# Two-layer decoder: RWKV and GLA mixer, attention, gated feed-forward

A Trainium2 kernel in Tile, and a series of changes to it. Each change is traced through the code, then its result is given.

The tokens are split into a first part of 448 (`NA`) and a second part of 640 (`NB`), and each layer runs projection, layer norm and a gated feed-forward on both parts, with activations and weights kept as float32r high and low pieces. Matmuls accumulate in PSUM banks drawn by `bank()`; the Vector and Activation engines evacuate them, the Pool engine helps to combine the results in SBUF, and DRAM buffers carry data between phases. `ffn` is a Python generator, so its 22 steps for the first part can be traced between attention heads and between the output tiles of `proj`, while in the last layer `s_ffn` handles the second part with a Strassen-like scheme of seven products. Tagged pools give each tile one of `bufs` slots at its first write and free it after its last traced access; dependencies traced in code order supply the waits that the data needs.

## The inputs

The reference program's inputs, by name, type and shape:

~~~text
x_prompt: float32 [1, 1024, 1024]
x_sample: float32 [1, 64, 1024]
state_a_wkv: float32 [1, 1, 8, 64, 64]
state_a_shift: float32 [1, 1, 1792]
state_b_gla: float32 [1, 1, 4, 64, 128]
cache_c_k: float32 [1, 1, 16, 128, 64]
cache_c_v: float32 [1, 1, 16, 128, 64]
w_in_mix: float32 [1, 1024, 3344]
a_mu: float32 [1, 1792]
a_w0: float32 [1, 512]
a_w2: float32 [1, 64, 512]
a_a0: float32 [1, 512]
a_a2: float32 [1, 64, 512]
a_g2: float32 [1, 128, 512]
a_k_k: float32 [1, 512]
a_k_a: float32 [1, 512]
a_r_k: float32 [1, 8, 64]
a_ln_w: float32 [1, 512]
a_ln_b: float32 [1, 512]
b_alpha_up: float32 [1, 16, 256]
b_alpha_bias: float32 [1, 256]
b_norm_w: float32 [1, 128]
w_out_mix: float32 [1, 1024, 1024]
c_w_qkv: float32 [1, 1024, 3072]
c_rel_bias: float32 [1, 16, 257]
c_w_o: float32 [1, 1024, 1024]
ln1_w: float32 [2, 1024]
ln1_b: float32 [2, 1024]
ln2_w: float32 [2, 1024]
ln2_b: float32 [2, 1024]
ffn_w_in: float32 [2, 1024, 5632]
ffn_w_out: float32 [2, 2816, 1024]
~~~

## The kernel

This version passes the check below. Parts that the changes do not touch are left out, as marked.

~~~python
from contextlib import ExitStack
from types import SimpleNamespace
import numpy as np
import concourse.bass as bass
import concourse.tile as tile
from concourse import mybir
F32 = mybir.dt.float32
F32R = mybir.dt.float32r
U8 = mybir.dt.uint8
AF = mybir.ActivationFunctionType
ALU = mybir.AluOpType
PS = bass.MemoryType.PSUM
DR = bass.MemoryType.DRAM
D = 1024
PA = 384
NA, NB = PA + 64, 1024 - PA
NM = max(NA, NB)
SMP = PA
HID = 2816
NHT = HID // 128
ALPHA = 4.0 ** 0.25
CW = -float(np.exp(-0.5))
NEG = -1e30
QH = (slice(0, 64), slice(64, 128))
MST = 128 * 128 + 128
SST = 8 * (16 * 64 + 16)
VO = {}
# ... lines 28 to 32 left out
NVEC = _o
def make_consts():
# ... lines 35 to 43 left out
    def bdm(m):
        return (m[:, None, :] & blk[:, :, None]).reshape(128, 128).astype(f)
# ... lines 46 to 50 left out
    def lev(w):
        r, q = t[:, None], s[None, :]
        return (r // w == q // w) & (r % w >= w // 2) & (q % w < w // 2)
    def levt(w):
        return np.concatenate([lev(w)[:64].T] * 2, 0)
    c["u8"] = np.concatenate([lev(32), levt(32), levt(64)], 1).astype(f)
    c["eye16"] = np.tile(np.eye(16, dtype=f).reshape(1, 256), (16, 1))
# ... lines 58 to 68 left out
class Kern:
# ... lines 70 to 76 left out
    def load_w(self, src, shape):
        nc = self.nc
        raw = self.wp.tile(shape, F32, tag="wr", name="wr", bufs=2)
        self.last_w = nc.sync.dma_start(raw, src).ins
        hi = self.wp.tile(shape, F32R, tag="wh", name="wh", bufs=self.WB)
        lo = self.wp.tile(shape, F32R, tag="wl", name="wl", bufs=self.WB)
# ... lines 83 to 90 left out
        return hi, lo
    def split(self, hi, lo, src, eng=None):
        self.A.copy(hi, src)
        (eng or self.V).tensor_tensor(lo, src, hi.bitcast(F32), op=ALU.subtract)
# ... lines 95 to 113 left out
    def bank(self):
        self.bcount += 1
        if self.gp2 and self.bcount % 8 > 2:
            return self.gp2.tile([128, 512], F32, tag="g2", name="gps", bufs=5)
        return self.gp.tile([128, 512], F32, tag="g", name="gps", bufs=3)
    def banks(self, hf):
        if hf == 0:
            return [(self.bank()[:, :NA], 0, NA)]
        return [(self.bank()[:, : NB // 2], o, NB // 2) for o in (0, NB // 2)]
    def setup(self):
        nc, tc, ctx = self.nc, self.tc, self.ctx
        self.WB = 4
        self.N = (NA, NB)
        self.gp = ctx.enter_context(tc.tile_pool(name="gp", bufs=3, space=PS))
        self.dp = ctx.enter_context(tc.tile_pool(name="dp", bufs=1, space=DR))
        self.cp = ctx.enter_context(tc.tile_pool(name="cp", bufs=1))
        self.xp = ctx.enter_context(tc.tile_pool(name="xp", bufs=1))
        self.wp = ctx.enter_context(tc.tile_pool(name="wp", bufs=2))
        self.xt = [self.xt_tiles(self.xp, 0), None]
        self.ident = self.cp.tile([128, 128], F32, name="ident")
        self.mhalf = self.cp.tile([128, 1], F32, name="mhalf")
        self.G.memset(self.mhalf, -0.5)
        self.one = self.cp.tile([128, 1], F32, name="one")
        self.G.memset(self.one, 1.0)
        d = lambda n, s, t=F32: self.dp.tile(s, t, name=n, tag=n)
        self.rkv_d = d("rkv_d", [3, 4, 128, NA + NB])
        self.xg_d = d("xg_d", [2, 128, NA + NB])
        self.rs_d = d("rs_d", [8, NA + NB])
        self.qkl_d = d("qkl_d", [3, 2, 128, NA + NB])
        self.gv_d = d("gv_d", [NA + NB, 512])
        self.sg_d = d("sg_d", [4, 128, NA + NB])
        self.x_d = d("x_d", [NA + NB, D])
        self.qd = d("qd", [2, D, NA + NB])
        self.kd = d("kd", [2, D, 1216])
        self.vd = d("vd", [1216, 2 * D])
        self.NSL, self.slot = 4, 0
        self.l_d = d("l_d", [self.NSL, 2 * MST])
        self.t_d = d("t_d", [self.NSL, 2 * MST])
        self.s_d = d("s_d", [self.NSL, 2 * SST])
        self.yg_d = d("yg_d", [8, 128, NM])
        self.og_d = d("og_d", [8, 128, NB])
        self.bias_d = d("bias_d", [16, 128, 384])
        self.brow_d = d("brow_d", [16, 384])
        self.base = (0, NA)
    def xt_tiles(self, pool, hf):
        n = (NA, NB)[hf]
        hi = pool.tile([128, 8, n], F32R, name=f"xh{hf}", tag=f"xh{hf}")
        lo = pool.tile([128, 8, n], F32R, name=f"xl{hf}", tag=f"xl{hf}")
        return SimpleNamespace(hi=hi, lo=lo, h=lambda kt: hi[:, kt, :], l=lambda kt: lo[:, kt, :])
    def xt_tiles_in(self, pool, m):
        hi = pool.tile([128, m, NB], F32R, name="xeh", tag="xeh")
        lo = pool.tile([128, m, NB], F32R, name="xel", tag="xel")
        a = self.xt[0]
        def tile_of(e, x):
            f = x.rearrange("p k t -> p (k t)")
            return lambda kt: e[:, kt, :] if kt < m else f[:, NB * (kt - m) : NB * (kt - m + 1)]
        return SimpleNamespace(h=tile_of(hi, a.hi), l=tile_of(lo, a.lo))
    def load_xt(self, hf, src=None, kts=range(8), cols=None, pool=None):
        x, cs = self.xt[hf], cols or slice(0, self.N[hf])
        n = cs.stop - cs.start
        for kt in kts:
            raw = pool.tile([128, n], F32, tag="yr", name="yraw", bufs=8) if pool else self.wp.tile([128, n], F32, tag="wr", name="xraw", bufs=2)
# ... lines 176 to 178 left out
    def mixer_consts(self, pool, tmp):
        nc, V = self.nc, self.V
        def ld(n, src, shape, dt=F32):
            t = pool.tile(shape, dt, name=n, tag=n)
            (nc.sync if n == "vec" else nc.sync).dma_start(t, src)
            setattr(self, n, t)
            return t
# ... lines 186 to 188 left out
        def mk(n, src, s, b):
            t = pool.tile([128, src.shape[1]], F32, name=n, tag=n)
            V.tensor_scalar(t, src, s, b, op0=ALU.mult, op1=ALU.add)
            setattr(self, n, t)
# ... lines 193 to 199 left out
        self.shA = pool.tile([128, 14], F32, name="shA", tag="shA")
        self.shS = pool.tile([128, 14], F32, name="shS", tag="shS")
        self.shP = pool.tile([128, 14], F32, name="shP", tag="shP")
# ... lines 203 to 205 left out
        self.u8 = pool.tile([128, 192], U8, name="u8", tag="u8")
        raw = tmp.tile([128, NM], F32, tag="sq", name="u8raw", bufs=3)[:, :192]
        nc.sync.dma_start(raw, self.a["c_u8"])
        V.tensor_copy(self.u8, raw)
        z = tmp.tile([128, NM], F32, tag="sq", name="zero", bufs=3)[:, :256]
# ... lines 211 to 218 left out
    def shift_evac(self, hf, ct, segs, pool):
        V, A, n = self.V, self.A, self.N[hf]
        t1 = pool.tile([128, NM], F32, tag="t1", name="t1", bufs=2)
        xs = pool.tile([128, NM], F32, tag="xs", name="xs", bufs=2)
# ... lines 223 to 225 left out
        def mix(c0, w, prev):
            V.scalar_tensor_tensor(xs[:, c0 : c0 + w], prev, mu, t1[:, c0 : c0 + w], op0=ALU.mult, op1=ALU.add)
# ... lines 228 to 242 left out
    def inproj_rwkv(self, hf, pool, w0={}):
        nc, V, A, G, T = self.nc, self.V, self.A, self.G, self.T
        n, c0 = self.N[hf], self.base[hf]
        for ct in (4, 5, 6, 7, 12, 13, 0, 8, 1, 9, 2, 10, 3, 11):
# ... lines 247 to 250 left out
            if ct < 12:
                which, p = ct // 4, ct % 4
                nc.sync.dma_start(self.rkv_d[which, p, :, c0 : c0 + n], xs)
                if which == 1:
                    sq = pool.tile([128, NM], F32, tag="sq", name="sq", bufs=3)
                    A.activation(sq[:, :n], xs, AF.Square, scale=self.kk[:, p : p + 1])
                    if p == 0:
                        ss = pool.tile([8, NM], F32, tag="ss", name="ss", bufs=1)
# ... lines 259 to 274 left out
    def rs8(self, hf, ss, pool):
        nc, V, A = self.nc, self.V, self.A
        n, c0 = self.N[hf], self.base[hf]
        y, t = (pool.tile([8, NM], F32, tag="sq", name="rs", bufs=3)[:, :n] for _ in range(2))
# ... lines 279 to 285 left out
    def inproj_gla(self, hf, pool):
        nc, V, A, G, T = self.nc, self.V, self.A, self.G, self.T
        n, c0, xt = self.N[hf], self.base[hf], self.xt[hf]
        raw = pool.tile([128, 8, 16], F32, tag="xar", name="xar", bufs=1)
        nc.sync.dma_start(raw, self.a["w_xa"])
        whl = pool.tile([128, 8, 32], F32R, tag="xaw", name="xaw", bufs=1)
# ... lines 292 to 298 left out
        xa = pool.tile([32, NM], F32, tag="xa", name="xa", bufs=1)
        for ps, s0, w in segs:
            V.tensor_copy(xa[:, s0 : s0 + w], ps[0:32, :])
        up = pool.tile([32, 256], F32, tag="up", name="up", bufs=1)
        nc.sync.dma_start(up, self.a["up2"])
        for p in range(2):
            segs = self.banks(hf)
            mn = pool.tile([128, NM], F32, tag="sq", name="mn", bufs=3)[:, :n]
            ab = pool.tile([128, NM], F32, tag="sq", name="abz", bufs=3)[:, :n]
# ... lines 308 to 315 left out
        for ct in range(4):
# ... lines 317 to 319 left out
            t = pool.tile([128, NM], F32, tag="t1", name="gq", bufs=2)
# ... lines 321 to 327 left out
        for i0 in range(0, n, 128):
# ... lines 329 to 331 left out
            t = pool.tile([128, 512], F32, tag="xs", name="gvs", bufs=2)
            A.copy(t[:m], ps)
            nc.sync.dma_start(self.gv_d[c0 + i0 : c0 + i0 + m, :], t[:m])
        for ct in range(4):
# ... lines 336 to 338 left out
            t = pool.tile([128, NM], F32, tag="t1", name="grg", bufs=2)
# ... lines 340 to 343 left out
    SB = {"a": 1, "b": 1, "c": 2, "d": 1}
    STAGE = {"pa": "a", "pb": "a", "pt": "a", "pz": "b", "ps": "c", "py": "c", "pss": "c", "gpa": "d", "gps": "d", "gpy": "d"}
    def sbank(self, name):
        tag = self.STAGE.get(name, "d")
        return self.sp_ps.tile([128, 512], F32, tag=tag, name=name, bufs=self.SB[tag])
    def bdx(self, eng, dst, src, m):
        eng.tensor_tensor(dst, src.unsqueeze(2).to_broadcast([128, m, 2, 64]),
                          self.bd3.unsqueeze(1).to_broadcast([128, m, 2, 64]), op=ALU.mult)
    def rw1(self, sp, p, n, g0):
        nc, V, A, G, T = self.nc, self.V, self.A, self.G, self.T
        W = 64 * n
        u = SimpleNamespace(p=p, n=n)
        pc = slice(128 * p, 128 * p + 128)
        def st(tag, w=W, bufs=1, rows=128):
            return sp.tile([rows, w], F32, tag=tag, name=tag, bufs=bufs)
        def ch(t):
            return t.rearrange("p (c s) -> p c s", c=n)
        gs = slice(g0, g0 + W)
        rkv = sp.tile([128, 3, W], F32, tag="rkv", name="rkv", bufs=3)
        nc.sync.dma_start(rkv, self.rkv_d[:, p, :, gs].rearrange("a p t -> p a t"))
        r, k, v = rkv[:, 0, :], rkv[:, 1, :], rkv[:, 2, :]
        xg = sp.tile([128, 2, W], F32, tag="xg", name="xg", bufs=2)
# ... lines 366 to 393 left out
        ar = sp.tile([128, n, 2, 64], F32, tag="ar", name="ar", bufs=2)
        bk = sp.tile([128, n, 2, 64], F32, tag="bk", name="bk", bufs=2)
# ... lines 396 to 405 left out
    def rw1b(self, sp, u):
        V, A, G, T, p, n = self.V, self.A, self.G, self.T, u.p, u.n
        W = 64 * n
        v, th, eb3, ar, bk = u.v, u.th, u.eb3, u.ar, u.bk
        bbk = sp.tile([128, 2 * n, 2, 64], F32, tag="bbk", name="bbk", bufs=1)
# ... lines 411 to 417 left out
        u.lab = sp.tile([128, n, 2, 64], F32, tag="lab", name="lab", bufs=2)
        V.tensor_tensor(u.lab, pb4[:, :, 0, :].unsqueeze(2).to_broadcast([128, n, 2, 64]),
                        self.mab.rearrange("p (b s) -> p b s", b=2).unsqueeze(1).to_broadcast([128, n, 2, 64]), op=ALU.mult)
        u.ro = sp.tile([128, n, 2, 2, 64], F32, tag="ro", name="ro", bufs=3)
        u.arb = sp.tile([64, n, 2, 64], F32, tag="arb", name="arb", bufs=3)
# ... lines 423 to 429 left out
        u.ec = sp.tile([64, 2, n], F32, tag="ec", name="ec", bufs=self.IF)
# ... lines 431 to 434 left out
        u.tok = sp.tile([128, n, 128], F32, tag="tok", name="tok", bufs=3)
# ... lines 436 to 440 left out
        u.sv = sp.tile([128, n, 2, 64], F32, tag="sv", name="sv", bufs=self.IF)
        u.uv = sp.tile([128, n, 2, 64], F32, tag="uv", name="uv", bufs=self.IF)
# ... lines 443 to 445 left out
        u.bon = sp.tile([128, W], F32, tag="bon", name="bon", bufs=self.IF)
        V.tensor_tensor(u.bon, pt[:, 256 : 256 + W], v, op=ALU.mult)
    def mats(self, d, n):
        return bass.AP(tensor=d.tensor, offset=d.offset, ap=[[128, 128], [MST, n], [1, 128]])
    def diag16(self, d, n):
        return bass.AP(tensor=d.tensor, offset=d.offset, ap=[[16 * 128 + 16, 8 * n], [128, 16], [1, 16]])
    def diag16s(self, d, n):
        return bass.AP(tensor=d.tensor, offset=d.offset, ap=[[16 * 64 + 16, 8 * n], [64, 16], [1, 16]])
    def rw2(self, sp, u):
# ... lines 455 to 459 left out
        lt = sp.tile([m, 16, 16], F32, tag="lt", name="lt", bufs=1)
        nc.sync.dma_start(lt, self.diag16(self.l_d[sl], n))
        x = sp.tile([m, 2, 16, 16], F32, tag="x16", name="x16", bufs=1)
        tmp = sp.tile([m, 64], F32, tag="t16", name="t16", bufs=1)
# ... lines 464 to 471 left out
        tt = sp.tile([128, n, 64], F32, tag="tt", name="tt", bufs=2)
        t0 = sp.tile([128, n, 128], F32, tag="t0", name="t0", bufs=1)
# ... lines 474 to 480 left out
        u.btt = sp.tile([128, n, 2, 64], F32, tag="btt", name="btt", bufs=3)
# ... lines 482 to 484 left out
        ys = sp.tile([128, n, 64], F32, tag="ys", name="ys", bufs=1)
        yb = sp.tile([128, n, 2, 64], F32, tag="yb", name="yb", bufs=1)
# ... lines 487 to 506 left out
    def state(self, sp, p, src=None):
        s = sp.tile([64, 2, 64], F32, tag=f"S{p}", name="S", bufs=2)
        if src is None:
            self.G.memset(s, 0.0)
        else:
            self.nc.sync.dma_start(s, src[p].rearrange("(h k) v -> k h v", h=2))
        return s
    def rw3(self, sp, u, S):
        V, A, G, T, p, n = self.V, self.A, self.G, self.T, u.p, u.n
        W = 64 * n
        def st(tag, w, bufs=2, rows=128):
            return sp.tile([rows, w], F32, tag=tag, name=tag, bufs=bufs)
        G.tensor_copy(u.sv[0:64, 0], S)
        ps = self.sbank("ps")
        for c in range(n):
# ... lines 522 to 534 left out
            S2 = u.sv[0:64, c + 1] if c + 1 < n else sp.tile([64, 2, 64], F32, tag=f"S{p}", name="S", bufs=2)
# ... lines 536 to 554 left out
    def rw4(self, sp, u, y0):
# ... lines 556 to 558 left out
        y = sp.tile([128, W], F32, tag="y", name="y", bufs=1)
# ... lines 560 to 571 left out
        def one(i):
            p, m, c0, smp = units[i]
            st[i] = self.rw1(sp, p, m, self.base[hf] + c0)
# ... lines 575 to 588 left out
    def wkv_out(self, sp, S, dst):
        ps = self.sbank("pso")
        self.T.transpose(ps[:, 0:64], S.rearrange("k h v -> k (h v)"), self.ident[:64, :64])
        t = sp.tile([128, 64], F32, tag="y", name="so", bufs=1)
        self.V.tensor_copy(t, ps[:, 0:64])
        self.nc.sync.dma_start(dst.rearrange("h v k -> (h v) k"), t)
    def gla_unit(self, sp, p, n, g0, S, y0):
        nc, V, A, G, T = self.nc, self.V, self.A, self.G, self.T
        W = 64 * n
        def st(tag, w=W, bufs=1):
            return sp.tile([128, w], F32, tag="g" + tag, name="g" + tag, bufs=bufs)
        def ch(t):
            return t.rearrange("p (c s) -> p c s", c=n)
        gs = slice(g0, g0 + W)
        qkl = sp.tile([128, 3, W], F32, tag="gqkl", name="gqkl", bufs=2)
        nc.sync.dma_start(qkl, self.qkl_d[:, p, :, gs].rearrange("a p t -> p a t"))
        vt = sp.tile([128, n, 128], F32, tag="gv", name="gv", bufs=2)
# ... lines 606 to 608 left out
        sg = sp.tile([128, 2, W], F32, tag="gsg", name="gsg", bufs=2)
# ... lines 610 to 616 left out
        qk = sp.tile([128, 2, W], F32, tag="gqk", name="gqk", bufs=1)
        V.scalar_tensor_tensor(qk[:, 0, :], qkl[:, 0, :], 0.125, eb, op0=ALU.mult, op1=ALU.mult)
        G.tensor_tensor(qk[:, 1, :], qkl[:, 1, :], enb, op=ALU.mult)
        bqk = sp.tile([128, 2, n, 128], F32, tag="gbqk", name="gbqk", bufs=1)
# ... lines 621 to 626 left out
        ba = sp.tile([128, n, 128], F32, tag="gba", name="gba", bufs=1)
# ... lines 628 to 630 left out
        kt = sp.tile([128, n, 128], F32, tag="gkt", name="gkt", bufs=1)
        A.copy(kt, pa[:, 256 : 256 + 128 * n].rearrange("p (c s) -> p c s", c=n))
        for c in range(n):
# ... lines 634 to 641 left out
            S2 = sp.tile([128, 128], F32, tag=f"gS{p}", name="gS", bufs=2)
            V.scalar_tensor_tensor(S2, ps[:, 128:256], ec, se, op0=ALU.mult, op1=ALU.add)
            S = S2
# ... lines 645 to 655 left out
            y = sp.tile([128, 2, 64], F32, tag="gy", name="gy", bufs=2)
# ... lines 657 to 660 left out
    def gla(self, hf, sp, n, S):
        nc = self.nc
        def tile(p):
            return sp.tile([128, 128], F32, tag=f"gS{p}", name="gS", bufs=2)
        if S is None:
            S = [None, None]
# ... lines 667 to 681 left out
    def toks(self, hf):
        n = self.N[hf]
        t = [(i, 128 * i, min(128, n - 128 * i)) for i in range((n + 127) // 128)]
        return [t[i] for i in (2, 0, 3, 1, 4)] if self.paired and hf else t
    def load_acc(self, hf, src, pool):
        acc = {}
        for i, t0, m in self.toks(hf):
            acc[i] = pool.tile([128, D], F32, tag="acc", name="acc", bufs=len(self.toks(hf)))
            self.nc.sync.dma_start(acc[i][:m], src[self.base[hf] + t0 : self.base[hf] + t0 + m, :])
        return acc
    def tsg(self, hf, acc, wsrc, pairs, hi, lo, first, after=None, packed=None, between=None):
        def load(nh):
            ws = []
            for pr in pairs:
                h_, l_ = self.load_w(wsrc(nh, pr), [128, 2, 512])
                ws += [(h_[:, j, :], l_[:, j, :]) for j in range(2)]
            return ws
        kts = [2 * pr + j for pr in pairs for j in range(2)]
        def part(ws, nh, i, t0, m):
            two = packed and m == 64
            ps = self.bank()
            if two:
                self.gemm_ts(ps, ws, packed, None, kts, lambda x: x[:, 0:128])
            else:
                self.gemm_ts(ps[:m], ws, hi, lo, kts, lambda x: x[:, t0 : t0 + m])
            a = acc[i][:m, 512 * nh : 512 * nh + 512]
            if first:
                self.V.scalar_tensor_tensor(a, a, ALPHA, ps[:m], op0=ALU.mult, op1=ALU.add)
            else:
                self.V.tensor_tensor(a, a, ps[:m], op=ALU.add)
            if two:
                self.V.tensor_tensor(a, a, ps[m:], op=ALU.add)
        if after is None or between:
            for nh in range(2):
                ws = load(nh)
                for i, t0, m in self.toks(hf):
                    part(ws, nh, i, t0, m)
                    if after and nh:
                        if between is not True:
                            between()
                        after(i)
        else:
            ws = [load(nh) for nh in range(2)]
            for i, t0, m in self.toks(hf):
                for nh in range(2):
                    part(ws[nh], nh, i, t0, m)
                after(i)
    def pack(self, pool):
        xt = self.xt[0]
        xs = pool.tile([128, 8, 128], F32R, tag="xpk", name="xpk", bufs=1)
        self.A.copy(xs[:, :, 0:64], xt.hi[:, :, SMP:])
        self.G.tensor_copy(xs[:, :, 64:128], xt.lo[:, :, SMP:])
        return lambda kt: xs[:, kt, :]
    def proj(self, hf, acc, wname, after, pool=None, between=None):
        xt = self.xt[hf]
        packed = self.pack(pool) if pool else None
        for i, g in enumerate((1, 0)):
            self.tsg(hf, acc, lambda nh, pr: self.a[wname][nh, pr], (2 * g, 2 * g + 1), xt.h, xt.l, i == 0, after if i else None, packed, between)
    def layer_norm(self, hf, acc, which, layer, out=None, transpose=True, sums=None):
        gb = self.ap.tile([128, 2, D], F32, tag="gb", name="gb", bufs=1)
        for j, s in enumerate("wb"):
            src = self.a[f"{which}_{s}"]
            self.nc.sync.dma_start(gb[:, j, :], bass.AP(tensor=src.tensor, offset=src.offset + layer * D, ap=[[0, 128], [1, D]]))
        V, A, G, T = self.V, self.A, self.G, self.T
        xt = self.xt[hf]
        def tile(i):
            t0 = 128 * i
            m = min(128, self.N[hf] - t0)
            a = acc[i][:m]
            halves = []
            bs = self.ap.tile([128, 2, 6], F32, tag="bs", name="bs", bufs=2)[:m]
            for j in range(2):
                V.bn_stats(bs[:, j, :], a[:, 512 * j : 512 * j + 512])
            mv = self.ap.tile([128, 2], F32, tag="mv", name="mv", bufs=2)[:m]
            V.bn_aggr(mv, bs)
            rstd = self.ap.tile([128, 1], F32, tag="rstd", name="rstd", bufs=2)[:m]
            G.tensor_scalar(rstd, mv[:, 1:2], 1.0, 1e-5, op0=ALU.mult, op1=ALU.add)
            G.tensor_tensor(rstd, rstd, self.mhalf[:m], op=ALU.pow)
            for j in range(2):
                c = slice(512 * j, 512 * j + 512)
                V.scalar_tensor_tensor(a[:, c], a[:, c], mv[:, 0:1], gb[:m, 0, c], op0=ALU.subtract, op1=ALU.mult)
                if j == 0:
                    A.mul(a[:, c], a[:, c], rstd)
                    G.tensor_tensor(a[:, c], a[:, c], gb[:m, 1, c], op=ALU.add)
                else:
                    V.scalar_tensor_tensor(a[:, c], a[:, c], rstd, gb[:m, 1, c], op0=ALU.mult, op1=ALU.add)
                if transpose:
                    ps = self.tpsum()
                    for k in range(4):
                        kt = 4 * j + k
                        T.transpose(ps[:, m * k : m * k + m], a[:, 128 * kt : 128 * kt + 128], self.ident[:m, :m])
                    p3 = ps[:, : 4 * m].rearrange("p (k t) -> p k t", k=4)
                    ks, ts = slice(4 * j, 4 * j + 4), slice(t0, t0 + m)
                    if sums is None:
                        self.split(xt.hi[:, ks, ts], xt.lo[:, ks, ts], p3)
                    else:
                        halves.append(p3)
            if sums is not None:
                sums(i, *halves)
            if out is not None:
                self.nc.sync.dma_start(out(t0, m), a)
        return tile
    GROUPS = (4, 8, 12, 16, 18, 22)
    def ffn(self, hf, layer, acc, hp, after, last=None):
        n, xt, V, A = self.N[hf], self.xt[hf], self.V, self.A
        hs = {}
        done = 0
        for j in range(NHT):
            wg = self.load_w(self.a["w_fi"][layer, j], [128, 8, 128])
            wu = self.load_w(self.a["w_fi"][layer, NHT + j], [128, 8, 128])
            sg = self.banks(hf)
            self.gemm_ws(wg, xt, sg)
            t = hp.tile([128, n], F32, tag="ht", name="ht", bufs=2)
            for ps, c0, w in sg:
                A.activation(t[:, c0 : c0 + w], ps, AF.Tanh, scale=0.5)
                V.scalar_tensor_tensor(t[:, c0 : c0 + w], t[:, c0 : c0 + w], 1.0, ps, op0=ALU.add, op1=ALU.mult)
            su = self.banks(hf)
            self.gemm_ws(wu, xt, su)
            for ps, c0, w in su:
                V.scalar_tensor_tensor(t[:, c0 : c0 + w], t[:, c0 : c0 + w], 0.5, ps, op0=ALU.mult, op1=ALU.mult)
            hh = hp.tile([128, SMP + 128 if hf == 0 else n], F32R, tag="hh", name="hh", bufs=self.HB)
            hl = hp.tile([128, SMP if hf == 0 else n], F32R, tag="hl", name="hl", bufs=self.HB)
            A.copy(hh[:, :n], t)
            m = hl.shape[1]
            V.tensor_tensor(hl, t[:, :m], hh[:, :m].bitcast(F32), op=ALU.subtract)
            if hf == 0:
                V.tensor_tensor(hh[:, n : n + 64], t[:, m:n], hh[:, m:n].bitcast(F32), op=ALU.subtract)
            hs[j] = (hh, hl)
            end = j + 1
            if end in self.GROUPS:
                self.tsg(hf, acc, lambda nh, pr: self.a["w_fo"][layer, nh, pr], range(done // 2, end // 2),
                         lambda kt: hs[kt][0], lambda kt: hs[kt][1], done == 0, after() if end == NHT else None,
                         (lambda kt: hs[kt][0][:, SMP : SMP + 128]) if hf == 0 else None, last)
                for i in range(done, end):
                    del hs[i]
                done = end
            yield j
    def s_operands(self, pool, tmp):
        V, A = self.V, self.A
        hi, lo = self.xt[1].hi, self.xt[1].lo
        H = slice(0, 320), slice(320, 640)
        K = slice(0, 4), slice(4, 8)
        x = {"A11": [(t[:, K[0], H[0]]) for t in (hi, lo)], "A12": [(t[:, K[1], H[0]]) for t in (hi, lo)],
             "A22": [(t[:, K[1], H[1]]) for t in (hi, lo)], "S1": [(t[:, K[0], H[1]]) for t in (hi, lo)]}
        for n in ("S2", "S3", "S4"):
            x[n] = [pool.tile([128, 4, 320], F32R, name=n + p, tag=n + p) for p in "hl"]
        held = set()
        def put(n, cs, src, eng=None):
            self.split(x[n][0][:, :, cs], x[n][1][:, :, cs], src, eng)
        def chunk(q, p):
            cs = slice(64 * (q % 5), 64 * (q % 5) + 64)
            own, other = (("A11", "A12"), ("S1", "A22"))[:: 1 if q < 5 else -1]
            here = (q + 5) % 10 in held
            for n, src in zip(own, p):
                if n != "S1" or not here:
                    put(n, cs, src)
            if not here:
                held.add(q)
                return
            def tmp_(n):
                return tmp.tile([128, 4, 64], F32, tag=n, name=n, bufs=1)
            def back(n, t):
                V.tensor_tensor(t, x[n][0][:, :, cs].bitcast(F32), x[n][1][:, :, cs].bitcast(F32), op=ALU.add)
                return t
            c, s, t = tmp_("sc"), tmp_("ss"), tmp_("st")
            u, v = tmp_("su"), s
            if q < 5:
                a11, a12 = p
                back("S1", c)
                V.tensor_tensor(s, c, back("A22", t), op=ALU.add)
            else:
                a11, a12 = back("A11", t), None
                A.copy(c, p[0])
                V.tensor_tensor(s, p[1], c, op=ALU.add)
            put("S1", cs, s, self.G)
            V.tensor_tensor(c, a11, c, op=ALU.subtract)
            put("S3", cs, c, self.G)
            V.tensor_tensor(u, s, a11, op=ALU.subtract)
            put("S2", cs, u, self.G)
            V.tensor_tensor(v, a12 or back("A12", t), u, op=ALU.subtract)
            put("S4", cs, v, self.G)
        def sums(i, p1, p2):
            for e in range(2):
                chunk(2 * i + e, [p[:, :, 64 * e : 64 * e + 64] for p in (p1, p2)])
        return x, sums
    def s_weights(self, j, layer, turn):
        V, A, G, nc = self.V, self.A, self.G, self.nc
        B = {}
        g, u = (turn("wr", F32) for _ in range(2))
        for t, c in ((g, j), (u, NHT + j)):
            nc.sync.dma_start(t, self.a["w_fi"][layer, c])
        b1, b2 = slice(0, 4), slice(4, 8)
        def put(names, src):
            m = src.shape[1]
            hi, lo = turn("wh", F32R)[:, :m], turn("wl", F32R)[:, :m]
            A.copy(hi, src)
            V.tensor_tensor(lo, src, hi.bitcast(F32), op=ALU.subtract)
            for i, n in enumerate(names):
                B[n] = hi[:, 4 * i : 4 * i + 4], lo[:, 4 * i : 4 * i + 4]
        put(("B11", "B21"), g)
        G.tensor_tensor(g[:, b1], u[:, b1], g[:, b1], op=ALU.subtract)
        G.tensor_tensor(u[:, b1], u[:, b2], u[:, b1], op=ALU.subtract)
        put(("B22",), u[:, b2])
        G.tensor_tensor(u[:, b2], u[:, b2], g[:, b1], op=ALU.subtract)
        put(("T3", "T2"), u)
        G.tensor_tensor(g[:, b2], g[:, b2], u[:, b2], op=ALU.subtract)
        put(("T1", "T4"), g)
        return B
    def s_ffn(self, layer, acc, x, hp, hidden, turn, after):
        V, A, G, T = self.V, self.A, self.G, self.T
        hs, done = {}, 0
        for j in range(NHT):
            B = self.s_weights(j, layer, turn)
            pa, pb, pc, pd, pe = (self.bank()[:, :320] for _ in range(5))
            def product(ps, xn, bn, first):
                (xh, xl), (wh, wl) = x[xn], B[bn]
                for kt in range(4):
                    T.matmul(ps, wh[:, kt, :], xh[:, kt, :], start=(first and kt == 0), stop=False, skip_group_check=True)
                    T.matmul(ps, wh[:, kt, :], xl[:, kt, :], start=False, stop=False, skip_group_check=True)
                    T.matmul(ps, wl[:, kt, :], xh[:, kt, :], start=False, stop=(kt == 3), skip_group_check=True)
            def tmp(n, w=320):
                return hp.tile([128, w], F32, tag=n, name=n, bufs=2)
            t = tmp("ht", 640)
            t1, t2 = t[:, :320], t[:, 320:]
            c1, c2, c3 = tmp("c1"), tmp("c2"), tmp("c3")
            product(pa, "A11", "B11", True)
            A.copy(c1, pa)
            product(pc, "S1", "T1", True)
            product(pb, "S2", "T2", True)
            V.tensor_tensor(c1, pb, c1, op=ALU.add)
            V.tensor_tensor(c2, pc, c1, op=ALU.add)
            product(pd, "S3", "T3", True)
            V.tensor_tensor(c3, pd, c2, op=ALU.add)
            product(pe, "S4", "B22", True)
            V.tensor_tensor(c2, pe, c2, op=ALU.add)
            product(pa, "A12", "B21", False)
            A.activation(t1, pa, AF.Tanh, scale=0.5)
            V.scalar_tensor_tensor(t1, t1, 1.0, pa, op0=ALU.add, op1=ALU.mult)
            G.tensor_tensor(t1, t1, c2, op=ALU.mult)
            product(pd, "A22", "T4", False)
            V.tensor_tensor(c1, pd, c1, op=ALU.add)
            A.activation(t2, c1, AF.Tanh, scale=0.5)
            V.scalar_tensor_tensor(t2, t2, 1.0, c1, op0=ALU.add, op1=ALU.mult)
            G.tensor_tensor(t2, t2, c3, op=ALU.mult)
            hh, hl = hidden(j)
            A.activation(hh, t, AF.Copy, scale=0.5)
            V.scalar_tensor_tensor(hl, t, 0.5, hh.bitcast(F32), op0=ALU.mult, op1=ALU.subtract)
            hs[j] = hh, hl
            end = j + 1
            if end in self.GROUPS:
                self.tsg(1, acc, lambda nh, pr: self.a["w_fo"][layer, nh, pr], range(done // 2, end // 2),
                         lambda kt: hs[kt][0], lambda kt: hs[kt][1], done == 0, after() if end == NHT else None)
                for i in range(done, end):
                    del hs[i]
                done = end
    def bias_setup(self, pool):
        nc = self.nc
        r = pool.tile([128, NA], F32, tag="ht", name="r", bufs=2)[0:16, 0:384]
        nc.sync.dma_start(r[:, 127:384], self.a["rel_flip"])
        self.V.tensor_copy(r[:, 0:127], r[:, 127:128].to_broadcast([16, 127]))
        nc.sync.dma_start(self.brow_d, r)
    def bias_copies(self, h):
        self.nc.sync.dma_start(self.bias_d[h], self.brow_d[h : h + 1, :].to_broadcast([128, 384]))
    def cache_setup(self, pool):
        nc, T = self.nc, self.T
        for q in range(4):
            cv = pool.tile([128, 4, 64], F32, tag="ck", name="cv", bufs=1)
            nc.sync.dma_start(cv, self.a["ck_v"][4 * q : 4 * q + 4].rearrange("h t d -> t h d"))
            hl = pool.tile([128, 4, 2, 64], F32R, tag="ckh", name="cvh", bufs=1)
            self.split(hl[:, :, 0, :], hl[:, :, 1, :], cv)
            nc.sync.dma_start(self.vd[1024:1152, 512 * q : 512 * q + 512], hl.rearrange("t h l d -> t (h l d)").bitcast(F32))
        for q in range(2):
            ck = pool.tile([128, 8, 64], F32, tag="ck", name="ck", bufs=1)
# ... lines 955 to 958 left out
            hi = pool.tile([128, 512], F32R, tag="ckh", name="ckh", bufs=1)
            lo = pool.tile([128, 512], F32R, tag="ckl", name="ckl", bufs=1)
# ... lines 961 to 964 left out
    def kcols(self, hf):
        return [(0, PA, 0), (SMP, 64, 1152)] if hf == 0 else [(0, NB, PA)]
    def qk(self, hf, hp, pool, bufs):
        nc, V, A, T, n, xt = self.nc, self.V, self.A, self.T, self.N[hf], self.xt[hf]
        c0 = self.base[hf]
        for ct in (hp, 8 + hp):
# ... lines 971 to 975 left out
            hi = pool.tile([128, n], F32R, tag="qh", name="qh", bufs=bufs)
            lo = pool.tile([128, n], F32R, tag="ql", name="ql", bufs=bufs)
            f = pool.tile([128, n], F32, tag="qf", name="qf", bufs=1) if isk else None
# ... lines 979 to 993 left out
            if hf == 0:
                T.transpose(ps[0:64, 0:128], f[:, SMP : SMP + 64], self.ident)
                kt = pool.tile([64, 128], F32, tag="kts", name="kts", bufs=1)
# ... lines 997 to 999 left out
            else:
                for j in range(4):
                    T.transpose(ps[:, 128 * j : 128 * j + 128], f[:, 512 - PA + 128 * j : 640 - PA + 128 * j], self.ident)
                kt = pool.tile([128, 4, 2, 64], F32, tag="kt", name="kt", bufs=1)
# ... lines 1004 to 1006 left out
    def vproj(self, hf, pool, bufs):
        nc, A, V, xt = self.nc, self.A, self.V, self.xt[hf]
        packed = self.pack(pool) if hf == 0 else None
        for nh in range(2):
# ... lines 1011 to 1014 left out
            for i, t0, m in self.toks(hf):
                ps = self.bank()
                if m == 64:
                    self.gemm_ts(ps, ws, packed, None, list(range(8)), lambda x: x[:, 0:128])
                    f = pool.tile([128, 512], F32, tag="vf", name="vf", bufs=1)
# ... lines 1020 to 1032 left out
                hl = pool.tile([128, 8, 2, 64], F32R, tag="vh", name="vh", bufs=bufs)
                self.split(hl[:m, :, 0, :], hl[:m, :, 1, :], (ps if f is None else f)[:m].rearrange("t (h d) -> t h d", h=8))
                nc.sync.dma_start(self.vd[r0 : r0 + m, 1024 * nh : 1024 * nh + 1024], hl[:m].rearrange("t h l d -> t (h l d)").bitcast(F32))
                if dst is not None:
                    if f is None:
                        f = pool.tile([128, 512], F32, tag="vf", name="vf", bufs=1)
                        A.copy(f, ps)
                    nc.sync.dma_start(dst.rearrange("h t d -> t h d"), f[:m].rearrange("t (h d) -> t h d", h=8))
    def attention(self, hf, hp, sp, parts=None):
# ... lines 1042 to 1047 left out
        vt = sp.tile([128, nkt, 2, 128], F32R, tag="vt", name="vt", bufs=1)
# ... lines 1049 to 1056 left out
        o = sp.tile([128, n], F32, tag="o", name="o", bufs=1)
# ... lines 1058 to 1062 left out
        for h in range(2):
            rows = slice(128 * hp + 64 * h, 128 * hp + 64 * h + 64)
            ks = sp.tile([128, kw], F32R, tag="ks", name="ks", bufs=2)
            qs = sp.tile([128, 2, n], F32R, tag="qs", name="qs", bufs=2)
# ... lines 1067 to 1074 left out
            bias = sp.tile([128, bw], F32, tag="bias", name="bias", bufs=2)
# ... lines 1076 to 1081 left out
            for grp in groups:
                ng, first = len(grp), grp[0][2][0][0]
                if parts is None:
                    ph, pl = (sp.tile([128, 9, 128], F32R, tag=t, name=t, bufs=self.PB) for t in ("ph", "pl"))
# ... lines 1086 to 1088 left out
                for i, (q0, m, keys) in enumerate(grp):
# ... lines 1090 to 1095 left out
                    sps = self.at_ps.tile([128, 2, 512], F32, tag="s", name="sps", bufs=1)
# ... lines 1097 to 1100 left out
                    s = sp.tile([128, bw], F32, tag="s", name="s", bufs=self.QB)
                    mx = sp.tile([128, 4], F32, tag="mx", name="mx", bufs=2)
# ... lines 1103 to 1110 left out
                    for j0 in range(0, len(keys), 4):
                        js = keys[j0 : j0 + 4]
                        tp = self.at_ps.tile([128, 512], F32, tag="t", name="tp", bufs=3)
# ... lines 1114 to 1126 left out
                op = self.at_ps.tile([128, 512], F32, tag="t", name="op", bufs=3)
# ... lines 1128 to 1142 left out
                t = sp.tile([64, 384], F32, tag="ot", name="ot", bufs=1)
                A.copy(t[:, : q1 - q0], op[64:128, : q1 - q0])
                V.tensor_tensor(o[64 * h : 64 * h + 64, q0:q1], op[0:64, : q1 - q0], t[:, : q1 - q0], op=ALU.add)
        if hf == 0:
            self.split(xt.h(hp), xt.l(hp), o)
        else:
            nc.scalar.dma_start(self.og_d[hp], o)
    def run(self):
        nc, tc, a = self.nc, self.tc, self.a
        self.setup()
        self.wkv_d = self.dp.tile([4, 128, 64], F32, name="wkv_d", tag="wkv_d")
        self.gla_d = self.dp.tile([2, 128, 128], F32, name="gla_d", tag="gla_d")
        self.JX = 6
        self.PB, self.QB, self.turn, self.AQ = 1, 2, 0, (1, 4)
        self.HB, self.PRE, self.JO, self.JM = 5, 4, 16, 14
        es_scan, es_one, es_ps = ExitStack(), ExitStack(), ExitStack()
        self.sp_ps = es_ps.enter_context(tc.tile_pool(name="scps", bufs=1, space=PS))
        self.tpsum = lambda: self.sbank("tps")
        mc = es_scan.enter_context(tc.tile_pool(name="mc", bufs=1, side="right"))
        es_yr = ExitStack()
        yp = es_yr.enter_context(tc.tile_pool(name="yr", bufs=1))
# ... lines 1164 to 1167 left out
        one = es_one.enter_context(tc.tile_pool(name="one", bufs=1))
        self.mixer_consts(mc, one)
        self.inproj_rwkv(0, one, w0)
        sc = es_scan.enter_context(tc.tile_pool(name="sc", bufs=1, side="right"))
# ... lines 1172 to 1181 left out
        self.xt[1] = self.xt_tiles_in(es_one.enter_context(tc.tile_pool(name="xb", bufs=1, side="right")), 8 - NA * 8 // NB)
# ... lines 1183 to 1190 left out
        self.ap = self.ctx.enter_context(tc.tile_pool(name="ap", bufs=1))
        es_a = ExitStack()
        pa = es_a.enter_context(tc.tile_pool(name="accA", bufs=1))
# ... lines 1194 to 1196 left out
        for p in range(2):
            s = sc.tile([128, 128], F32, tag=f"gS{p}", name="gS", bufs=2)
            nc.sync.dma_start(s, self.gla_d[p])
            gS.append(s)
        S = []
# ... lines 1202 to 1211 left out
        hp = es_a.enter_context(tc.tile_pool(name="hpA", bufs=1))
        for j in self.ffn(0, 0, acc0, hp, lambda: self.layer_norm(0, acc0, "ln2", 0, xd(0))):
# ... lines 1214 to 1218 left out
            if j == 8:
                with tc.tile_pool(name="as", bufs=1) as asp:
# ... lines 1221 to 1228 left out
        xbp = self.ctx.enter_context(tc.tile_pool(name="xb2", bufs=1, side="right"))
        self.xt[1] = self.xt_tiles(xbp, 1)
        es_b = ExitStack()
        accp = es_b.enter_context(tc.tile_pool(name="accB", bufs=1))
        with tc.tile_pool(name="qp", bufs=1) as qp:
            self.vproj(0, qp, 2)
            for hp in range(8):
                if hp == self.JX:
                    with tc.tile_pool(name="yr1", bufs=1, side="right") as yp:
# ... lines 1238 to 1242 left out
        self.at_ps = es_at.enter_context(tc.tile_pool(name="atps", bufs=1, space=PS))
        self.tpsum = lambda: self.at_ps.tile([128, 512], F32, tag="t", name="tps", bufs=3)
        self.proj(1, acc1, "w_om", self.layer_norm(1, acc1, "ln1", 0))
        with tc.tile_pool(name="at0", bufs=1, side="right") as atp:
            for hp in range(8):
                self.attention(0, hp, atp)
        hp = es_b.enter_context(tc.tile_pool(name="hpB", bufs=1))
# ... lines 1250 to 1252 left out
        accA = self.ctx.enter_context(tc.tile_pool(name="accA1", bufs=1, side="right"))
        acc0 = self.load_acc(0, self.x_d, accA)
        with tc.tile_pool(name="xs", bufs=1, side="right") as xsp:
# ... lines 1256 to 1260 left out
        with tc.tile_pool(name="at1", bufs=1, side="right") as atp:
            es_p = ExitStack()
            pp = es_p.enter_context(tc.tile_pool(name="pp", bufs=1, side="right"))
            pp = [pp.tile([128, 18, 128], F32R, tag=t, name=t, bufs=1) for t in ("ph", "pl")]
            with tc.tile_pool(name="vp1", bufs=1, side="right") as qp:
                self.vproj(1, qp, 2)
            with tc.tile_pool(name="qp1", bufs=1, side="right") as qp:
# ... lines 1268 to 1272 left out
            ph, pl = (xbp.tile([128, 40, 128], F32R, tag=t, name=t, bufs=1) for t in ("xh1", "xl1"))
            parts = [(ph[:, o : o + 18], pl[:, o : o + 18]) for o in (0, 18)]
            hp = es_a.enter_context(tc.tile_pool(name="hpA1", bufs=1))
            outA = lambda t0, m: a["y_s"] if t0 == SMP else a["y_p"][t0 : t0 + m, :]
            f = self.ffn(0, 1, acc0, hp, lambda: self.layer_norm(0, acc0, "ln2", 1, outA, transpose=False), True)
            for hp in range(len(self.AQ), 8):
                self.attention(1, hp, atp, parts)
                for _ in range(2):
                    next(f)
        es_at.close()
        self.gp2 = self.ctx.enter_context(tc.tile_pool(name="gp2", bufs=1, space=PS))
        self.tpsum = self.bank
        for j in f:
            if j == self.JM:
                accp = self.ctx.enter_context(tc.tile_pool(name="accB1", bufs=1, side="right"))
                self.xt[1] = self.xt_tiles(xbp, 1)
                with tc.tile_pool(name="yr2", bufs=1, side="right") as yp, tc.issue_after(self.last_w):
                    self.load_xt(1, self.og_d, (4, 5, 6, 7, 0, 1, 2, 3), pool=yp)
                self.paired = True
                acc1 = self.load_acc(1, self.x_d, accp)
                xs, sums = self.s_operands(self.ctx.enter_context(tc.tile_pool(name="sx", bufs=1, side="right")),
                                           self.ctx.enter_context(tc.tile_pool(name="st", bufs=1, side="right")))
                self.proj(1, acc1, "w_o", self.layer_norm(1, acc1, "ln1", 1, sums=sums), between=lambda: next(f, None))
        es_a.close()
        hp = self.ctx.enter_context(tc.tile_pool(name="hpB1", bufs=1))
        outB = lambda t0, m: a["y_p"][PA + t0 : PA + t0 + m, :]
        spaces = [[t.rearrange("p k t -> p (k t)")[:, NB * i : NB * i + NB] for t in (self.xt[0].hi, self.xt[0].lo)] for i in range(5)]
        turns = {"wr": 0, "wh": 0, "wl": 0}
        def turn(kind, dt):
            n = turns[kind]
            turns[kind] += 1
            if kind == "wr":
                pool, tag, bufs = ((self.wp, "wr", 2), (accA, "acc", 4))[n // 2 % 2]
            else:
                pool, tag, bufs = (((self.wp, kind, self.WB),) * 4 + ((hp, kind, 1), (accA, "acc", 4)))[n % 6]
            return pool.tile([128, 8, 128], dt, tag=tag, name=kind, bufs=bufs)
        self.s_ffn(1, acc1, xs, hp, lambda j: spaces[j % 5], turn,
                   lambda: self.layer_norm(1, acc1, "ln2", 1, outB, transpose=False))
def layout(inputs):
    g = lambda n: np.asarray(inputs[n])
    x = np.concatenate([g("x_prompt")[0, :PA], g("x_sample")[0], g("x_prompt")[0, PA:]], 0)
    d = {"x": x}
    xt = x.T.reshape(8, 128, NA + NB).transpose(1, 0, 2)
    d["xt0"], d["xt1"] = xt[:, :, :NA], xt[:, :, NA:]
    def ws(w):
        return w.reshape(8, 128, -1, 128).transpose(2, 1, 0, 3)
    def ts(w):
        return w.reshape(w.shape[0] // 256, 2, 128, -1, 512).transpose(3, 0, 2, 1, 4)
    wi = g("w_in_mix")[0]
    ga = 1792
    d["w_in"] = ws(np.concatenate([wi[:, :ga], wi[:, ga : ga + 512], wi[:, ga + 1040 :]], 1))
    d["w_gv"] = ts(wi[:, ga + 512 : ga + 1024])[0]
    d["w_xa"] = wi[:, ga + 1024 : ga + 1040].reshape(8, 128, 16).transpose(1, 0, 2)
    d["up2"] = np.concatenate([g("b_alpha_up")[0]] * 2, 0)
    col = lambda v: v.reshape(-1, 128).T
    d["vec"] = np.concatenate(
        [col(g(n).reshape(-1)) for n in ("a_mu", "a_w0", "a_a0", "a_k_k", "a_k_a", "a_r_k")]
        + [col(g(n).reshape(-1)) for n in ("a_ln_w", "a_ln_b", "b_alpha_bias", "b_norm_w", "state_a_shift")], 1)
    z = np.zeros((64, 512), np.float32)
    d["w2z"] = np.concatenate([g("a_w2")[0], z], 0)
    d["a2z"] = np.concatenate([z, g("a_a2")[0]], 0)
    d["g2"] = g("a_g2")[0]
    d["wkv0"] = g("state_a_wkv").reshape(8, 64, 64).transpose(0, 2, 1).reshape(4, 128, 64)
    d["gla0"] = g("state_b_gla").reshape(2, 128, 128)
    d["w_om"] = ts(g("w_out_mix")[0])
    wq = g("c_w_qkv")[0]
    d["w_qk"] = ws(wq[:, :2048])
    d["w_v"] = ts(wq[:, 2048:])
    d["w_o"] = ts(g("c_w_o")[0])
    d["rel_flip"] = g("c_rel_bias")[0][:, ::-1]
    d["ck_k"], d["ck_v"] = g("cache_c_k").reshape(16, 128, 64), g("cache_c_v").reshape(16, 128, 64)
    d["w_fi"] = np.stack([ws(w) for w in g("ffn_w_in")])
    d["w_fo"] = np.stack([ts(w) for w in g("ffn_w_out")])
    for n in ("ln1_w", "ln1_b", "ln2_w", "ln2_b"):
        d[n] = g(n)
    for n, c in make_consts().items():
        d["c_" + n] = c
    return {n: np.ascontiguousarray(v) for n, v in d.items()}
OUTS = (("y_p", (D, D)), ("y_s", (64, D)), ("p_wkv", (8, 64, 64)), ("p_shift", (14, 128)), ("p_gla", (2, 128, 128)),
        ("p_k", (16, 512, 64)), ("p_v", (16, 512, 64)), ("s_wkv", (8, 64, 64)), ("s_shift", (14, 128)),
        ("s_gla", (2, 128, 128)), ("s_k", (16, 64, 64)), ("s_v", (16, 64, 64)))
SHAPES = ((1, 1024, D), (1, 64, D), (1, 1, 8, 64, 64), (1, 1, 1792), (1, 1, 4, 64, 128), (1, 1, 16, 512, 64),
          (1, 1, 16, 512, 64), (1, 1, 8, 64, 64), (1, 1, 1792), (1, 1, 4, 64, 128), (1, 1, 16, 64, 64), (1, 1, 16, 64, 64))
def kernel(**inputs):
# ... lines 1357 to 1360 left out
    for n, arr in layout(inputs).items():
        arrays[f"in_{n}"] = arr
        aps[n] = nc.dram_tensor(f"in_{n}", arr.shape, mybir.dt.from_np(arr.dtype), kind="ExternalInput").ap()
    for i, (n, shape) in enumerate(OUTS):
        aps[n] = nc.dram_tensor(f"out_{i}_dram", shape, F32, kind="ExternalOutput").ap()
# ... lines 1366 to 1370 left out
~~~

## The check

Each version is built for the chip and then run in the instruction-level simulator with its race detector on. The run must end, and the outputs must be finite and agree with the reference within bounds. A version can fail by a data race (a PSUM bank conflict among them), a semaphore race, a deadlock, NaN or inf, wrong values, a read of memory that it has not written, or a refusal by the build. The simulator fills memory that was never written with NaN and refuses most reads of bytes that still belong to an earlier tile. Tile gives a tile its slot at its first write; tiles of one tag take their slots in the order in which the code first writes them, while other ready work may be reordered; a deadlock over slots is found when the kernel is built.

## Change 1, to the kernel above

~~~diff
--- before.py
+++ after.py
@@ -718,7 +718,7 @@
                     part(ws, nh, i, t0, m)
                     if after and nh:
                         if between is not True:
-                            between()
+                            between(i)
                         after(i)
         else:
             ws = [load(nh) for nh in range(2)]
@@ -737,7 +737,7 @@
         packed = self.pack(pool) if pool else None
         for i, g in enumerate((1, 0)):
             self.tsg(hf, acc, lambda nh, pr: self.a[wname][nh, pr], (2 * g, 2 * g + 1), xt.h, xt.l, i == 0, after if i else None, packed, between)
-    def layer_norm(self, hf, acc, which, layer, out=None, transpose=True, sums=None):
+    def layer_norm(self, hf, acc, which, layer, out=None, transpose=True, sums=None, later=None):
         gb = self.ap.tile([128, 2, D], F32, tag="gb", name="gb", bufs=1)
         for j, s in enumerate("wb"):
             src = self.a[f"{which}_{s}"]
@@ -778,7 +778,9 @@
                         halves.append(p3)
             if sums is not None:
                 sums(i, *halves)
-            if out is not None:
+            if out is not None and later is not None:
+                later.append(lambda: self.nc.sync.dma_start(out(t0, m), a))
+            elif out is not None:
                 self.nc.sync.dma_start(out(t0, m), a)
         return tile
     GROUPS = (4, 8, 12, 16, 18, 22)
@@ -869,7 +871,7 @@
         B = {}
         g, u = (turn("wr", F32) for _ in range(2))
         for t, c in ((g, j), (u, NHT + j)):
-            nc.sync.dma_start(t, self.a["w_fi"][layer, c])
+            self.last_w = nc.sync.dma_start(t, self.a["w_fi"][layer, c]).ins
         b1, b2 = slice(0, 4), slice(4, 8)
         def put(names, src):
             m = src.shape[1]
@@ -887,11 +889,15 @@
         G.tensor_tensor(g[:, b2], g[:, b2], u[:, b2], op=ALU.subtract)
         put(("T1", "T4"), g)
         return B
-    def s_ffn(self, layer, acc, x, hp, hidden, turn, after):
+    def s_ffn(self, layer, acc, x, hp, hidden, turn, after, later):
         V, A, G, T = self.V, self.A, self.G, self.T
         hs, done = {}, 0
         for j in range(NHT):
             B = self.s_weights(j, layer, turn)
+            if j == 1:
+                with self.tc.issue_after(self.last_w):
+                    for store in later:
+                        store()
             pa, pb, pc, pd, pe = (self.bank()[:, :320] for _ in range(5))
             def product(ps, xn, bn, first):
                 (xh, xl), (wh, wl) = x[xn], B[bn]
@@ -1154,7 +1160,7 @@
         self.gla_d = self.dp.tile([2, 128, 128], F32, name="gla_d", tag="gla_d")
         self.JX = 6
         self.PB, self.QB, self.turn, self.AQ = 1, 2, 0, (1, 4)
-        self.HB, self.PRE, self.JO, self.JM = 5, 4, 16, 14
+        self.HB, self.PRE, self.JO, self.JM = 5, 4, 16, 16
         es_scan, es_one, es_ps = ExitStack(), ExitStack(), ExitStack()
         self.sp_ps = es_ps.enter_context(tc.tile_pool(name="scps", bufs=1, space=PS))
         self.tpsum = lambda: self.sbank("tps")
@@ -1273,8 +1279,9 @@
             ph, pl = (xbp.tile([128, 40, 128], F32R, tag=t, name=t, bufs=1) for t in ("xh1", "xl1"))
             parts = [(ph[:, o : o + 18], pl[:, o : o + 18]) for o in (0, 18)]
             hp = es_a.enter_context(tc.tile_pool(name="hpA1", bufs=1))
+            later = []
             outA = lambda t0, m: a["y_s"] if t0 == SMP else a["y_p"][t0 : t0 + m, :]
-            f = self.ffn(0, 1, acc0, hp, lambda: self.layer_norm(0, acc0, "ln2", 1, outA, transpose=False), True)
+            f = self.ffn(0, 1, acc0, hp, lambda: self.layer_norm(0, acc0, "ln2", 1, outA, transpose=False, later=later), True)
             for hp in range(len(self.AQ), 8):
                 self.attention(1, hp, atp, parts)
                 for _ in range(2):
@@ -1292,7 +1299,7 @@
                 acc1 = self.load_acc(1, self.x_d, accp)
                 xs, sums = self.s_operands(self.ctx.enter_context(tc.tile_pool(name="sx", bufs=1, side="right")),
                                            self.ctx.enter_context(tc.tile_pool(name="st", bufs=1, side="right")))
-                self.proj(1, acc1, "w_o", self.layer_norm(1, acc1, "ln1", 1, sums=sums), between=lambda: next(f, None))
+                self.proj(1, acc1, "w_o", self.layer_norm(1, acc1, "ln1", 1, sums=sums), between=lambda i: next(f) if i < 4 else None)
         es_a.close()
         hp = self.ctx.enter_context(tc.tile_pool(name="hpB1", bufs=1))
         outB = lambda t0, m: a["y_p"][PA + t0 : PA + t0 + m, :]
@@ -1302,12 +1309,12 @@
             n = turns[kind]
             turns[kind] += 1
             if kind == "wr":
-                pool, tag, bufs = ((self.wp, "wr", 2), (accA, "acc", 4))[n // 2 % 2]
+                pool, tag, bufs = ((self.wp, "wr", 2), (accA, "acc", 4))[n > 3 and n // 2 % 2]
             else:
-                pool, tag, bufs = (((self.wp, kind, self.WB),) * 4 + ((hp, kind, 1), (accA, "acc", 4)))[n % 6]
+                pool, tag, bufs = (((self.wp, kind, self.WB),) * 4 + ((hp, kind, 1), (accA, "acc", 4)))[n % 6 if n > 11 else n % 5]
             return pool.tile([128, 8, 128], dt, tag=tag, name=kind, bufs=bufs)
         self.s_ffn(1, acc1, xs, hp, lambda j: spaces[j % 5], turn,
-                   lambda: self.layer_norm(1, acc1, "ln2", 1, outB, transpose=False))
+                   lambda: self.layer_norm(1, acc1, "ln2", 1, outB, transpose=False), later)
 def layout(inputs):
     g = lambda n: np.asarray(inputs[n])
     x = np.concatenate([g("x_prompt")[0, :PA], g("x_sample")[0], g("x_prompt")[0, PA:]], 0)
~~~

The change defers the last layer's stores of `acc0` into `later`, issues them in `s_ffn` at `j == 1`, moves `JM` to 16, limits `between` to four steps and alters the early `turn` rotation. Two things are to be checked: whether every deferred store is traced before a `turn` tile takes an `accA` slot, and whether the final `ffn` group's `layer_norm` runs after `proj` has finished with `gb`.

`s_weights` draws two `wr` tiles and four `wh` and `wl` pairs per step. The index `n > 3 and n // 2 % 2` is 0 for `n` 0 to 5, so `n` 6, at step 3, is the first `wr` in `accA`. For `wh` and `wl`, `n % 5` never reaches entry 5, `n` 12 to 15 give entries 0 to 3, and `n` 17, at step 4, is the first in `accA`. The four stores are traced at `j == 1`, each lambda keeping its own call's `t0`, `m` and `a`. They follow `self.last_w`, a load that needs only a `wp` slot freed by step 0. So every store precedes any reuse of an `acc` slot, whose release includes it.

The attention loop takes steps 0 to 11 and `for j in f` takes 12 to 16, where `proj` starts. Its tiles run 2, 0, 3, 1, 4, and `i < 4` gives four calls, steps 17 to 20. Step 21, the one with `end == NHT`, is taken after `proj` returns. The `ln2` load of `gb` is therefore traced after `tile(4)`, the last `ln1` reader, and the single slot passes in code order.

Verdict: it passes the check.

Result: the version passed the check.

## Change 2, on top of change 1

~~~diff
--- before.py
+++ after.py
@@ -1160,7 +1160,7 @@
         self.gla_d = self.dp.tile([2, 128, 128], F32, name="gla_d", tag="gla_d")
         self.JX = 6
         self.PB, self.QB, self.turn, self.AQ = 1, 2, 0, (1, 4)
-        self.HB, self.PRE, self.JO, self.JM = 5, 4, 16, 16
+        self.HB, self.PRE, self.JO, self.JM = 5, 4, 16, 17
         es_scan, es_one, es_ps = ExitStack(), ExitStack(), ExitStack()
         self.sp_ps = es_ps.enter_context(tc.tile_pool(name="scps", bufs=1, space=PS))
         self.tpsum = lambda: self.sbank("tps")
~~~

The change raises `JM` from 16 to 17, so the four `next(f)` calls made inside `proj` advance `ffn` through steps 18 to 21. Two things are to be checked: whether the single `gb` slot can pass between the `ln1` and `ln2` calls of `layer_norm` in the order traced, and whether the `wh` and `wl` slots suffice for the weights that `proj` and `ffn` hold together.

Step 17 is finished when `proj` begins. `proj` walks its tiles as 2, 0, 3, 1, 4 and calls `between(i)` before `after(i)`, so step 21 is traced before `after(1)`. There `end == NHT`; `after()` traces the `ln2` load of `gb`, and `tsg` then traces four `ln2` tiles while `ln1` tiles 1 and 4 have yet to read the old `gb`.

`gb` has `bufs=1`, so the `ln2` load waits for `ln1` tiles 1 and 4. Meanwhile `ln2` tiles 0 and 1 run `bn_stats` and `bn_aggr` and fill both `mv` slots; the subtraction that reads `mv[:, 0:1]` also reads the `ln2` `gb`, so neither slot is freed. Tile 2 gets no `mv`, so tiles 2 and 3 keep both `bs` slots. `ln1` tile 1 is next in `bs` order, gets no slot, and never reaches its read of the old `gb`. The circle is closed.

`proj` holds two `wh` and two `wl` tiles for `nh` 1; `wg` and `wu`, or later pairs 9 and 10, take two more, which fits `self.WB` of 4. Those counts suffice, but the build cannot get past `gb`.

Verdict: it deadlocks.

Result: the version deadlocked.

~~~text
DeadlockException: Deadlock detected!
Tile wr_29265 (needed by I-29267, InstDMACopy from kernel.py::874) is waiting for a slot of tag 'acc' of pool 'accA1' (bufs=4); all of that tag's slots are held by acc_20265, acc_20267, acc_20269, acc_20271.
Tile gb_28547 (needed by I-28548, InstDMACopy from kernel.py::744) is waiting for a slot of tag 'gb' (without tag= or offset=, a tile's tag is its name) of pool 'ap' (bufs=1); all of that tag's slots are held by gb_27802.
Tile wr_28999 (needed by I-29001, InstDMACopy from kernel.py::874) is waiting for a slot of tag 'wr' (without tag= or offset=, a tile's tag is its name) of pool 'wp' (bufs=2); all of that tag's slots are held by wr_28868, wr_28869.
[cut]
~~~

## Change 3, on top of change 1

~~~diff
--- before.py
+++ after.py
@@ -718,7 +718,7 @@
                     part(ws, nh, i, t0, m)
                     if after and nh:
                         if between is not True:
-                            between(i)
+                            between()
                         after(i)
         else:
             ws = [load(nh) for nh in range(2)]
@@ -1299,7 +1299,7 @@
                 acc1 = self.load_acc(1, self.x_d, accp)
                 xs, sums = self.s_operands(self.ctx.enter_context(tc.tile_pool(name="sx", bufs=1, side="right")),
                                            self.ctx.enter_context(tc.tile_pool(name="st", bufs=1, side="right")))
-                self.proj(1, acc1, "w_o", self.layer_norm(1, acc1, "ln1", 1, sums=sums), between=lambda i: next(f) if i < 4 else None)
+                self.proj(1, acc1, "w_o", self.layer_norm(1, acc1, "ln1", 1, sums=sums), between=lambda: next(f, None))
         es_a.close()
         hp = self.ctx.enter_context(tc.tile_pool(name="hpB1", bufs=1))
         outB = lambda t0, m: a["y_p"][PA + t0 : PA + t0 + m, :]
~~~

The change calls `between` without an index, so `proj` advances `ffn` by one step before the norm of each of its five token tiles instead of four. Two things are to be checked: whether the `ln1` reads of `gb` can all finish before the `ln2` call writes its one slot, and whether the `bs`, `mv` and `rstd` tiles of both calls can be first written in code order.

`for j in f` has taken step 16 when `proj` starts, and `toks` orders its five tiles 2, 0, 3, 1, 4. Five calls of `next(f, None)` take steps 17 to 21. The fifth comes between `part` and `after(4)`, and step 21 has `end == NHT`, so the `ln2` `layer_norm` and its four tiles are traced before `ln1` tile 4. That tile still reads the `ln1` `gb`. With `bufs=1`, the `ln2` load can get the slot only once tile 4 has run.

`bs`, `mv` and `rstd` have two slots each, filled in code order: the four `ln2` tiles first, then `ln1` tile 4. `ln2` tiles 0 and 1 take both `mv` slots and hold them, because the scaling that reads `mv[:, 0:1]` needs the `ln2` `gb`; their `rstd` tiles are held as well. `V.bn_aggr(mv, bs)` of tile 2 has no `mv` slot, so tiles 2 and 3 hold both `bs` slots. `ln1` tile 4 then finds no `bs`, cannot start its norm, and never releases the old `gb`. Each wait needs the next: `gb` on `bs`, `bs` on `mv`, `mv` on `gb`.

Verdict: it deadlocks.

Result: the version deadlocked.

~~~text
DeadlockException: Deadlock detected!
Tile wr_29265 (needed by I-29267, InstDMACopy from kernel.py::874) is waiting for a slot of tag 'acc' of pool 'accA1' (bufs=4); all of that tag's slots are held by acc_20265, acc_20267, acc_20269, acc_20271.
Tile gb_28610 (needed by I-28611, InstDMACopy from kernel.py::744) is waiting for a slot of tag 'gb' (without tag= or offset=, a tile's tag is its name) of pool 'ap' (bufs=1); all of that tag's slots are held by gb_27653.
Tile st_28847 (needed by I-28849, InstTensorTensor from kernel.py::846) is waiting for a slot of tag 'st' (without tag= or offset=, a tile's tag is its name) of pool 'st' (bufs=1); all of that tag's slots are held by st_28826.
[cut]
~~~

## Change 4, on top of change 1

~~~diff
--- before.py
+++ after.py
@@ -909,23 +909,25 @@
                 return hp.tile([128, w], F32, tag=n, name=n, bufs=2)
             t = tmp("ht", 640)
             t1, t2 = t[:, :320], t[:, 320:]
-            c1, c2, c3 = tmp("c1"), tmp("c2"), tmp("c3")
             product(pa, "A11", "B11", True)
+            c1 = tmp("c1")
             A.copy(c1, pa)
+            product(pb, "S2", "T2", True)
+            c2 = tmp("c2")
+            V.tensor_tensor(c2, pb, c1, op=ALU.add)
             product(pc, "S1", "T1", True)
-            product(pb, "S2", "T2", True)
-            V.tensor_tensor(c1, pb, c1, op=ALU.add)
-            V.tensor_tensor(c2, pc, c1, op=ALU.add)
-            product(pd, "S3", "T3", True)
-            V.tensor_tensor(c3, pd, c2, op=ALU.add)
-            product(pe, "S4", "B22", True)
-            V.tensor_tensor(c2, pe, c2, op=ALU.add)
+            product(pb, "S3", "T3", False)
+            c3 = tmp("c3")
+            V.tensor_tensor(c3, pb, c1, op=ALU.add)
+            V.tensor_tensor(c3, pc, c3, op=ALU.add)
             product(pa, "A12", "B21", False)
             A.activation(t1, pa, AF.Tanh, scale=0.5)
             V.scalar_tensor_tensor(t1, t1, 1.0, pa, op0=ALU.add, op1=ALU.mult)
+            product(pc, "S4", "B22", False)
+            V.tensor_tensor(c2, pc, c2, op=ALU.add)
             G.tensor_tensor(t1, t1, c2, op=ALU.mult)
-            product(pd, "A22", "T4", False)
-            V.tensor_tensor(c1, pd, c1, op=ALU.add)
+            product(pb, "A22", "T4", False)
+            V.tensor_tensor(c1, pb, c1, op=ALU.add)
             A.activation(t2, c1, AF.Tanh, scale=0.5)
             V.scalar_tensor_tensor(t2, t2, 1.0, c1, op0=ALU.add, op1=ALU.mult)
             G.tensor_tensor(t2, t2, c3, op=ALU.mult)
@@ -1152,7 +1154,7 @@
         if hf == 0:
             self.split(xt.h(hp), xt.l(hp), o)
         else:
-            nc.scalar.dma_start(self.og_d[hp], o)
+            nc.sync.dma_start(self.og_d[hp], o)
     def run(self):
         nc, tc, a = self.nc, self.tc, self.a
         self.setup()
~~~

The change reorders the products in `s_ffn` to accumulate in `pa`, `pb` and `pc` alone, allocates `c1` to `c3` later, and stores `og_d` from the sync queue. Two things are to be checked: whether `c1`, `c2` and `c3` still receive the same sums when `pb` and `pc` accumulate after being read, and whether `pd` and `pe`, drawn but unwritten, keep no bank from later tiles.

Let P be A11·B11, copied to `c1`. `c2` starts as S2·T2 + P. `pb` then adds S3·T3, so `c3` is P + S2·T2 + S3·T3, and `pc` adds S1·T1 to it. `pc` next adds S4·B22, making `c2` P + S2·T2 + S1·T1 + S4·B22; `pb` adds A22·T4, making `c1` P + S2·T2 + S3·T3 + A22·T4. The version it starts from forms the same three sums. `bank()` returns a `[128, 512]` F32 tile, one whole bank, and `first` False gives `start=False` throughout. The Trainium skill, "PSUM — Partial Sum Buffer", says that only TensorE changes the written bits and that a synchronised read inside a group is allowed. Each later matmul is ordered after the traced read of its bank.

Five `bank()` calls still advance `bcount`, but a slot is given at the first write, and nothing writes `pd` or `pe`. Three live banks per step fit even the three slots of tag `g`.

The `og_d` store reads the same `o`, and its completion is tracked on the sync queue too.

Verdict: it passes the check.

Result: the version passed the check.
